# A change to a kernel

A Trainium2 kernel in raw Bass. Each change is traced through the code before it is run; then its result is given, and at the end why.

## The inputs

From the reference program:

~~~python
D_MODEL = 1024
BATCH = 1
SEQ = 1024
DEPTH = 1
DEC_BATCH = 8
DEC_SEQ = 1
PAST_LEN = 8192
PAGE_SIZE = 128
E_CONV = D_MODEL
E_POOL = D_MODEL
CONV_WIDTH = 31
CONV_BUF = CONV_WIDTH - 1
POOL_WINDOWS = (2, 4, 8, 16)
N_POOL_GROUPS = len(POOL_WINDOWS)
POOL_GROUP = E_POOL // N_POOL_GROUPS
POOL_BUF = max(POOL_WINDOWS) - 1
N_BRANCH = 2
D_IN = 3 * E_CONV + 2 * E_POOL + N_BRANCH * D_MODEL
RMS_EPS = 1e-6
LN_EPS = 1e-5
kernel_name = "conv_pool_gated_hybrid_step"
_drawn_inputs = setup_inputs
def setup_inputs(seed: int = 0) -> dict:
    key = jax.random.key(seed)
    ks = jax.random.split(key, 24)
    f32 = jnp.float32
    nrm = lambda k, s, sc: jax.random.normal(k, s, f32) * sc
    return {
        "x_prompt": nrm(ks[0], (BATCH, SEQ, D_MODEL), 1.0),
        "x_sample": nrm(ks[1], (DEC_BATCH, DEC_SEQ, D_MODEL), 1.0),
        "state_conv": nrm(ks[2], (DEPTH, DEC_BATCH, CONV_BUF, E_CONV), 1.0),
        "state_pool": nrm(ks[3], (DEPTH, DEC_BATCH, POOL_BUF, E_POOL), 1.0),
        "c_prompt": nrm(ks[4], (BATCH, D_MODEL), 1.0),
        "c_sample": nrm(ks[5], (DEC_BATCH, D_MODEL), 1.0),
        "w_ada": nrm(ks[6], (DEPTH, D_MODEL, 3 * D_MODEL), 0.5 * D_MODEL ** -0.5),
        "b_ada": nrm(ks[7], (DEPTH, 3 * D_MODEL), 0.01),
        "g_norm": 1.0 + nrm(ks[8], (DEPTH, D_MODEL), 0.02),
        "w_in": nrm(ks[9], (DEPTH, D_MODEL, D_IN), D_MODEL ** -0.5),
        "w_dw": nrm(ks[10], (DEPTH, CONV_WIDTH, E_CONV), CONV_WIDTH ** -0.5),
        "b_dw": nrm(ks[11], (DEPTH, E_CONV), 0.01),
        "ln_g": 1.0 + nrm(ks[12], (DEPTH, E_CONV), 0.02),
        "ln_b": nrm(ks[13], (DEPTH, E_CONV), 0.01),
        "w_a_out": nrm(ks[14], (DEPTH, E_CONV, D_MODEL), E_CONV ** -0.5),
        "w_grp": nrm(ks[15], (DEPTH, N_POOL_GROUPS, POOL_GROUP, POOL_GROUP), POOL_GROUP ** -0.5),
        "pool_scale": 1.0 + nrm(ks[16], (DEPTH, E_POOL), 0.1),
        "w_b_out": nrm(ks[17], (DEPTH, E_POOL, D_MODEL), E_POOL ** -0.5),
        "w_out": nrm(ks[18], (DEPTH, D_MODEL, D_MODEL), D_MODEL ** -0.5),
        "g_final": 1.0 + nrm(ks[19], (D_MODEL,), 0.02),
    }
def setup_inputs(seed=0):
    import zlib
    import numpy as np
    out = dict(_drawn_inputs(seed))
    spreads = {}
    factors = {'b_ada': 4.135,
     'g_norm': 2.839,
     'b_dw': 8.0,
     'ln_g': 8.0,
     'ln_b': 8.0,
     'pool_scale': 5.896,
     'g_final': 2.836}
    for name, (base, spread) in spreads.items():
        noise = np.random.default_rng([zlib.crc32(name.encode()), seed]).standard_normal(out[name].shape)
        drawn = base * np.exp(spread * noise) if base else spread * noise
        out[name] = __import__('jax').numpy.asarray(drawn.astype(out[name].dtype))
    for name, factor in factors.items():
        out[name] = (out[name] * factor).astype(out[name].dtype)
    return out
~~~

## The kernel

This version passes the check below. Parts that the changes do not touch are left out, as marked.

~~~python
from contextlib import ExitStack
import concourse.bass as bass
from concourse import mybir
F32 = mybir.dt.float32
F32R = mybir.dt.float32r
ACT = mybir.ActivationFunctionType
ALU = mybir.AluOpType
AX_X = mybir.AxisListType.X
P = 128
D = 1024
SEQ = 1024
NSAMP = 8
TOK = SEQ + NSAMP
CHUNKS = 3
CW = TOK // CHUNKS
KT = D // P
PAIRS = KT // 2
CONV_W = 31
CONV_BUF = CONV_W - 1
POOL_MAX = 16
POOL_BUF = POOL_MAX - 1
DOUBLINGS = 4
NMOD = 1 + NSAMP
ADA_CHUNK = 512
ADA_BLOCKS = ADA_CHUNK // P
QUAD = 32
QUADS = P // QUAD
QCOLS = TOK // QUADS
TOKBS = 4
TOKB = CW // TOKBS
RMS_EPS = 1e-6
LN_EPS = 1e-5
HALF = TOK // 2
HALVES = (slice(0, HALF), slice(HALF, TOK))
QW = HALF // 2
KH = KT // 2
FORM_COLS = KH * P
FIRST_JOBS = [("glu_gate", 0), ("glu_gate", 1), ("glu_value", 0), ("glu_value", 1)]
JOB_B = len(FIRST_JOBS)
JOB_A = JOB_B + KT
JOB_OUT = JOB_A + KT
JOBS = JOB_OUT + KT
PAIR_ORDER = [
# ... lines 44 to 48 left out
N = len(PAIR_ORDER)
PAIR_OF = {pair: n for n, pair in enumerate(PAIR_ORDER)}
MIX_IN = {3: (0, 0), 4: (0, 1), 10: (1, 0), 11: (1, 1), 16: (2, 0), 17: (2, 1), 23: (3, 0), 24: (3, 1)}
FIRST_PAIR_BLOCK = len(FIRST_JOBS)
MAIN_B = FIRST_PAIR_BLOCK + 2 * N
MIX_WIDTH = 2 * P
STORED = {"conv_z": "silu_z", "merge_a": "sig_a", "merge_b": "sig_b"}
STORES = [n for n, (kind, _) in enumerate(PAIR_ORDER) if kind in STORED]
W_IN_PART = {"glu_value": 0, "glu_gate": 1, "conv_z": 2, "pool_in": 3, "pool_z": 4, "merge_a": 5, "merge_b": 6}
def item_table():
    items = [(form, 0) for form in ("P1", "P5", "P6", "P2", "P7")]
    for n in range(1, N):
        items += [("P1", n), ("P3", n - 1), ("P6", n), ("P4", n - 1), ("P7", n)]
        if n in MIX_IN:
            items += [("MIX", n), ("P2", n), ("P5", n)]
        else:
            items += [("P5", n), ("P2", n)]
    return items + [("P4", N - 1), ("P3", N - 1)]
ITEMS = item_table()
LAST = len(ITEMS)
AT = {item: q for q, item in enumerate(ITEMS)}
SUM_OF = {"P5": 0, "P6": 1, "P7": 2, "P3": 3}
T_OF = {"P6": 0, "P7": 1, "P5": 2, "P4": 3}
# ... lines 72 to 84 left out
ACT_OUT = act_output_table()
def pool_step_table():
    steps = {}
    for g in range(PAIRS):
        slot = AT["P3", PAIR_OF["pool_in", g]] + 2
        for x in range(2):
            for level in range(g + 1):
                steps[slot] = (g, x, level)
                slot += 1
            steps[slot] = (g, x, "out")
            slot += 1
    return steps
POOL_STEPS = pool_step_table()
POOL_OUT_AT = {(g, x): slot for slot, (g, x, step) in POOL_STEPS.items() if step == "out"}
POOL_HI_AT = {slot + 1: gx for gx, slot in POOL_OUT_AT.items()}
POOL_LO_AT = {slot + 3: gx for gx, slot in POOL_OUT_AT.items()}
SLOT_COST = 2745
LAG = 1500
COST = {"lo": 580, "half": 680, "tap": 1165, "first_tap": 1900, "last_tap": 2270, "level": 1130, "out": 2100, "pool_lo": 1150, "mix": 1370}
def value_slots(form):
    return [-2] + [AT[form, PAIR_OF["glu_value", g]] for g in range(1, PAIRS)]
GV_AT = {"P3": value_slots("P3"), "P4": value_slots("P4")}
# ... lines 107 to 147 left out
TAPS, REST_TAPS = tap_table()
Y_STORE_AT = {max(slot for slot in TAPS if (g, 0) in TAPS[slot] or (g, 1) in TAPS[slot]) + 7: g for g in range(PAIRS - 1)}
def later(form, kind, slots):
    return {(AT[form, PAIR_OF[kind, g]] if (kind, g) in PAIR_OF else 0) + slots: g for g in range(PAIRS)}
MEAN_AT = {3 * 9 + 1: 0, 3 * 9 + 2: 1, 3 * 12 + 1: 2, 3 * 12 + 2: 3}
TAP0_AT = {GV_AT[form][g] + 2: (g, x) for g in range(PAIRS) for x, form in enumerate(("P3", "P4")) if (g, x) != (0, 0)}
CONV_STORE_AT = later("P3", "glu_value", 9)
CONV_EXT_AT = later("P4", "glu_value", 14)
POOL_STORE_AT = later("P3", "pool_in", 10)
POOL_EXT_AT = {POOL_OUT_AT[g, 1] + 9: g for g in range(PAIRS)}
B_STORE_AT = {AT["MIX", n] + 9: gx for n, gx in MIX_IN.items()}
WARM_SUMS = 14
WARM_TILE = 1
WARM_SPREAD = 5
WARM_ADA = 2
WARM_TURN = 3
WARM_FIRST = 4
WARM_FINAL = 6
SUMS_0_AT = 5
SUMS_1_AT = 6
SPREAD_AT = 3
OUT_PARTS = [(0, 0, 4), (0, 4, KT), (1, 0, 4), (1, 4, KT), (2, 0, 2), (2, 2, 4), (2, 4, 6), (2, 6, KT)]
B_HI = [0, 1, 2, 3, 8, 9, 10, 11]
B_LO = [4, 5, 6, 7, 12, 13, 14, 15]
N_PAR = CONV_W + 2
N_POOLC = DOUBLINGS + 1 + 2 * POOL_MAX
def lo_count(s):
    return 2 + s + 1 if s < JOB_B else s + 1
def raw_count(s):
    return 16 * (s // 2 + 1) if s < JOB_B else 16 * (s // 2)
def build(nc, t):
    with ExitStack() as ctx:
        base = (nc.sbuf_base + 31) // 32 * 32
        def at(name, shape, dt, offset):
            return nc.alloc_sbuf_tensor_at(name, [P] + shape, dt, offset=offset)
        ROW = TOK * 4
        zone_h = base
        zone_g = zone_h + 2 * KT * ROW
        zone_b = zone_g + 2 * KT * ROW
        zone_rest = zone_b + KT * ROW + 448
        hr = at("hr", [2 * KT, TOK], F32R, zone_h)
        hf = at("hf", [2 * KT, TOK], F32, zone_h)
        gr = at("gr", [2 * KT, TOK], F32R, zone_g)
        gf = at("gf", [2 * KT, TOK], F32, zone_g)
# ... lines 192 to 197 left out
        def place(name, shape, dt):
            size = 4
            for n in shape:
                size *= n
            o = cursor[0]
            cursor[0] += (size + 31) // 32 * 32
            return at(name, shape, dt, o)
# ... lines 205 to 249 left out
        G_NORM, LN_G, LN_B, G_FINAL = range(4)
        ps8 = ctx.enter_context(nc.psum_tensor("ps8", [P, 8, 512], F32))
        ps = ps8[:, 0:6, :].rearrange("p (s c) t -> p s c t", s=2)
        aux = ps8[:, 6:8, :]
        def ps_job(s):
            return ps[:, s % 2, :, 0:CW]
        def bank_a(n):
            return ps8[:, n % 2 * 2:n % 2 * 2 + 2, 0:QW]
        bank_b = ps8[:, 4:6, 0:QW]
        bank_c = ps8[:, 6:8, 0:QW]
        def halves(ap):
            return ap.rearrange("p (c t) -> p c t", c=2)
        def row_of(n, x):
            kind = PAIR_ORDER[n][0]
            if kind == "glu_gate":
                return sig[:, x, :]
            if kind == "glu_value":
                return conv_u[:, x, CONV_BUF:CONV_BUF + TOK]
            if kind == "pool_in":
                return pool_u[:, x, POOL_MAX:POOL_MAX + TOK]
            return stage_lo[:, x, :] if kind == "pool_z" else stage_hi[:, x, :]
        def ring(q):
            if q >= LAST:
                s, half = (q - LAST) % 2, (q - LAST) // 2
                cols_ = slice(half * FORM_COLS, (half + 1) * FORM_COLS)
                return w_hi[:, s, cols_], w_lo[:, s, cols_]
            if q < 2:
                cols_ = slice(q * FORM_COLS, (q + 1) * FORM_COLS)
                return w_hi[:, 0, cols_], w_lo[:, 0, cols_]
            return hr[:, q % 4, HALF:HALF + FORM_COLS], hr[:, KT + q % 4, HALF:HALF + FORM_COLS]
        def item_columns(q):
            return MIX_WIDTH if q < LAST and ITEMS[q][0] == "MIX" else FORM_COLS
        ada_bank = [ps[:, 1, 0, :], aux[:, 1, :], aux[:, 0, :], aux[:, 1, :]]
        x_sums = aux[:, 0, 0:QCOLS]
        rstd_bank = [ps[:, 0, 0, 0:QCOLS], ps[:, 0, 1, 0:QCOLS], ps[:, 0, 2, 0:QCOLS], ps[:, 1, 2, 0:QCOLS]]
        def by_chunk(ap):
            return ap.rearrange("p (c t) -> p c t", c=CHUNKS)
        def cols(c):
            return slice(c * CW, (c + 1) * CW)
        def sem(name):
            return ctx.enter_context(nc.semaphore(name))
        c_loaded = sem("c_loaded")
        small_loaded = sem("small_loaded")
        par_loaded = sem("par_loaded")
        x_loaded = [sem(f"x_loaded{i}") for i in range(4)]
        ada_loaded = [[sem(f"ada_loaded{i}_{half}") for half in range(2)] for i in range(4)]
        gate_loaded = sem("gate_loaded")
        raw_full = [sem("raw_full0"), sem("raw_full1")]
        first_half_loaded = [sem("first_half_loaded0"), sem("first_half_loaded1")]
        raw_loaded = [sem(f"raw_loaded{i}") for i in range(4)]
        ext_conv_loaded = sem("ext_conv_loaded")
        ext_pool_loaded = sem("ext_pool_loaded")
        b_loaded = [sem(f"b_loaded{i}") for i in range(6)]
        sigb_loaded = [sem(f"sigb_loaded{i}") for i in range(4)]
# ... lines 304 to 311 left out
        out_stored = sem("out_stored")
# ... lines 313 to 391 left out
        f_spread = sem("f_spread")
        x_new_scaled = sem("x_new_scaled")
        y_out_ready = sem("y_out_ready")
# ... lines 395 to 397 left out
        def _(sp):
# ... lines 399 to 402 left out
            for q in range(4):
                for half in range(2):
                    k = slice(half * KT // 2, (half + 1) * KT // 2)
                    sp.dma_start(ada_raw[:, q, k, :], t["w_ada"][q][:, k, :]).then_inc(ada_loaded[q][half], 16)
                if q == 0:
                    for s in range(2):
# ... lines 409 to 411 left out
            def load_ext_conv(g):
                sp.dma_start(ext_conv[:, :, 0:CONV_BUF, :], t["state_conv"][:, 2 * g:2 * g + 2]).then_inc(ext_conv_loaded, 16)
            def load_ext_pool(g):
                sp.dma_start(ext_pool[:, :, 0:POOL_BUF, :], t["state_pool"][:, 2 * g:2 * g + 2]).then_inc(ext_pool_loaded, 16)
# ... lines 416 to 420 left out
            def store_y(g):
                for x in range(2):
                    sp.wait_ge(conv_done, 2 * g + x + 1)
                sp.dma_start(t["y_conv"][:, 2 * g:2 * g + 2], conv_y[:]).then_inc(y_free, 16)
# ... lines 425 to 452 left out
            for q in range(LAST):
# ... lines 454 to 463 left out
                elif form == "P1":
                    sp.dma_start(raw4[:, q % 4, :], t["w_main"][m0][:, lower]).then_inc(raw_loaded[q % 4], 16)
                elif form == "P2":
                    sp.dma_start(raw4[:, q % 4, :], t["w_main"][m0][:, upper]).then_inc(raw_loaded[q % 4], 16)
                elif form == "P4":
                    sp.dma_start(raw4[:, q % 4, :], t["w_main"][m0 + 1][:, upper]).then_inc(raw_loaded[q % 4], 16)
                else:
                    sp.wait_ge(sum_added[n // 2 % 2], 64 * (n // 4 + 1))
                    sp.dma_start(raw4[:, q % 4, :], t["w_sums"][n, SUM_OF[form]]).then_inc(raw_loaded[q % 4], 16)
            def load_b(e):
                sp.dma_start(gf[:, B_LO[e]:B_LO[e] + 1, :], t["b"][:, e:e + 1]).then_inc(b_loaded[e], 16)
            def load_first_b(s, half):
                q = LAST + 2 * half + s
                sp.wait_ge(item_lo, q - 3)
                sp.dma_start(raw4[:, q % 4, :], t["w_main"][MAIN_B + s][:, (lower, upper)[half]]).then_inc(raw_loaded[q % 4], 16)
            load_first_b(0, 0)
            for x in range(2):
# ... lines 481 to 492 left out
            def load_main(s):
                if s < JOB_B + 4:
                    sp.wait_ge(item_lo, LAST + 4)
                else:
                    sp.wait_ge(w_lo_done, lo_count(s - 2))
                sp.dma_start(w_raw[:, s % 2, :], t["w_main"][MAIN_B + s - JOB_B]).then_inc(raw_full[s % 2], 16)
# ... lines 499 to 501 left out
            for k in range(2, 4):
                sp.wait_ge(stage_free[k], 16 * len(STORES))
            sp.dma_start(hf[:, KT:KT + 2, :], t["sig_b"][:, 0:2]).then_inc(sigb_loaded[0], 16)
            store_y(PAIRS - 1)
            sp.wait_ge(c12_out, N)
# ... lines 507 to 509 left out
            for n in range(4):
                if n == 3:
                    sp.wait_ge(y_free, 16 * PAIRS)
                rows = slice(2 * n, 2 * n + 2)
                sp.dma_start(bf[:, rows, :], t["y_conv"][:, rows]).then_inc(y_loaded[n], 16)
            for n in range(1, 4):
                rows = slice(2 * n, 2 * n + 2)
                sp.dma_start(hf[:, KT + 2 * n:KT + 2 * n + 2, :], t["sig_b"][:, rows]).then_inc(sigb_loaded[n], 16)
            load_main(JOB_B + 4)
            load_main(JOB_B + 5)
            sp.wait_ge(y_sq_summed, KT - 1)
            sp.dma_start(hf[:, 0:KT, :], t["silu_z"]).then_inc(siluz_loaded, 16)
            for s in range(JOB_B + 6, JOB_A + 2):
                load_main(s)
            sp.wait_ge(pe_done, JOB_A)
            sp.dma_start(gf[:, KT:KT + 2, :], t["sig_a"][:, 0:2]).then_inc(siga_loaded[0], 16)
            sp.dma_start(gate_raw[:], t["w_ada"][4]).then_inc(gate_loaded, 16)
            load_main(JOB_A + 2)
            sp.dma_start(gf[:, KT + 2:2 * KT, :], t["sig_a"][:, 2:KT]).then_inc(siga_loaded[1], 16)
            load_main(JOB_A + 3)
            load_main(JOB_A + 4)
            sp.wait_ge(gate_done, 1)
            sp.dma_start(gate_raw[:], t["w_ada"][5]).then_inc(gate_loaded, 16)
            for s in range(JOB_A + 5, JOB_OUT + 3):
                load_main(s)
            sp.wait_ge(pe_done, JOB_OUT)
            sp.dma_start(hf[:, 0:2, :], t["x_t"][:, 0:2]).then_inc(xres_loaded[0], 16)
            load_main(JOB_OUT + 3)
            sp.dma_start(hf[:, 2:KT, :], t["x_t"][:, 2:KT]).then_inc(xres_loaded[1], 16)
            for s in range(JOB_OUT + 4, JOBS):
                load_main(s)
            for n, (c, m0, m1) in enumerate(OUT_PARTS):
                sp.wait_ge(y_out_ready, n + 1)
                sp.dma_start(t["y"][:, m0:m1, cols(c)], hf[:, KT + m0:KT + m1, cols(c)]).then_inc(out_stored, 16)
            sp.wait_ge(out_stored, 16 * len(OUT_PARTS))
            sp.wait_ge(conv_state_stored, 32 * PAIRS)
            sp.wait_ge(pool_state_stored, 32 * PAIRS)
        def sum_inputs(c):
            first = FIRST_PAIR_BLOCK + 4 * c
            tiles0, tiles1 = (t["w_main"][first + x:first + 4:2].rearrange("a p c -> p a c") for x in range(2))
            return tiles0[:, :, 0:FORM_COLS], tiles0[:, :, FORM_COLS:], tiles1[:, :, 0:FORM_COLS], tiles1[:, :, FORM_COLS:]
        def sum_output(c, n):
            return t["w_sums"][2 * c:2 * c + 2, n].rearrange("a p c -> p a c")
        @block.gpsimd
        def _(pool):
            nc.gpsimd.memset(c_act[:], 0.0).then_inc(c_padded, 1)
            nc.gpsimd.memset(ones[:], 1.0 / D)
            nc.gpsimd.memset(eps[:, 0:1], RMS_EPS)
            nc.gpsimd.memset(row_mean[:], 0.0)
            nc.gpsimd.memset(eps[:, 1:2], LN_EPS).then_inc(ones_ready, 1)
            def add_row(r):
                pool.wait_ge(y_free, 16 * (r // 2 + 1))
                if r:
                    pool.wait_ge(mean_added, 16 * r)
                pool.dma_start(row_mean[:], t["y_conv"][:, r, :], accum_op=ALU.add).then_inc(mean_added, 16)
# ... lines 565 to 605 left out
        def _(pe):
            def modulation_product(bank, k, w):
                quad = slice(k % QUADS * QUAD, (k % QUADS + 1) * QUAD)
                return nc.tensor.matmul(bank[quad, :], c_act[:, k, :], w[:, k, :], start=(k < QUADS), stop=(k >= KT - QUADS),
                                        tile_position=(0, k % QUADS * QUAD))
            def modulation_turn(bank, rows):
                for j in range(ADA_BLOCKS):
                    last = nc.tensor.matmul(bank[:, j * NMOD:(j + 1) * NMOD], rows[:, j * P:(j + 1) * P], pick[:], start=True, stop=True)
                return last
            def keep_warm(n):
                for _ in range(n):
                    nc.tensor.matmul(ps[:, 1, 1, 0:P], ones[:], ones[:], start=True, stop=True)
            def ada(q):
# ... lines 619 to 624 left out
                for half in range(2):
                    pe.wait_ge(ada_loaded[q][half], 16)
                    for k in range(half * KT // 2, (half + 1) * KT // 2):
                        last = modulation_product(ada_bank[q], k, ada_raw[:, q, :, :])
# ... lines 629 to 632 left out
            def turn(q):
                pe.wait_ge(ada_rows_ready, q + 1)
                modulation_turn(ada_bank[q], ada_rows[:, q % 2, :]).then_inc(ada_turned, 1)
            def square_sums(e):
                for g in range(QUADS):
                    quad = slice(g * QUAD, (g + 1) * QUAD)
                    last = nc.tensor.matmul(x_sums[quad, :], ones[:, 0:QUAD], hf[:, e, g * QCOLS:(g + 1) * QCOLS],
                                            start=(e == 0), stop=(e == KT - 1), tile_position=(0, g * QUAD))
                return last
            def spread_rstd():
                pe.wait_ge(x_inverse_ready, 1)
                for g in range(QUADS):
                    nc.tensor.matmul(rstd_bank[g], eye[:, g * QUAD:g * QUAD + 1].broadcast_to([P, P]), x_rstd,
                                     start=True, stop=True).then_inc(x_spread, 1)
            def token_sums(out, row, done):
                nc.tensor.matmul(out, ones[:], row, start=True, stop=True).then_inc(done, 1)
            pe.wait_ge(ones_ready, 1)
            keep_warm(WARM_SUMS)
# ... lines 651 to 657 left out
            pe.wait_ge(small_loaded, 64)
            def k_step(s_par, k, w_cols, rhs_hi, rhs_lo, n_k, chunks=range(CHUNKS)):
                wh = w_hi[:, s_par, w_cols]
                wl = w_lo[:, s_par, w_cols]
                for c in chunks:
                    out = ps[:, s_par, c, 0:CW]
                    nc.tensor.matmul(out, wh, rhs_hi[:, cols(c)], start=(k == 0), stop=False)
                    nc.tensor.matmul(out, wh, rhs_lo[:, cols(c)], start=False, stop=False)
                for c in chunks:
                    last = nc.tensor.matmul(ps[:, s_par, c, 0:CW], wl, rhs_hi[:, cols(c)], start=False, stop=(k == n_k - 1))
                return last
            def h_step(i, k):
                return k_step(i % 2, k, slice(k * P, (k + 1) * P), hr[:, k, :], hr[:, KT + k, :], KT)
            def first_job(s):
                pe.wait_ge(w_lo_done, lo_count(s))
                pe.wait_ge(act_evac, s - 1)
                for k in range(KT):
                    last = h_step(s, k)
                last.then_inc(pe_done, 1)
            together = KT - 3
            def first_steps(k, jobs=(0, 1)):
                if k == 0:
                    pe.wait_ge(w_lo_done, 2)
                if k == KT // 2:
                    pe.wait_ge(w_lo_done, 4)
                pe.wait_ge(h_lo_done, k + 1)
                for i in jobs:
                    h_step(i, k)
# ... lines 686 to 727 left out
            def t_product(q, bank, form, start=False):
                j = T_OF[form]
                if q == AT[form, 0]:
                    pe.wait_ge(t_lo_done, j + 1)
                block_product(q, bank, tr[:, j, 0], tr[:, j, 1], start=start).then_inc(item_done, 1)
# ... lines 733 to 773 left out
            def job(s_par, hi, lo, after_k=None, before_k=None):
                for k in range(KT):
                    if before_k:
                        before_k(k)
                    last = k_step(s_par, k, slice(k * P, (k + 1) * P), hi[k], lo[k], KT)
                    if after_k:
                        after_k(k)
                last.then_inc(pe_done, 1)
            b_hi = [gr[:, k, :] for k in B_HI]
            b_lo = [gr[:, k, :] for k in B_LO]
            def mean_third(k):
                if k == KH:
                    pe.wait_ge(mean_ready, 1)
                    token_sums(aux[:, 0, 0:CW], row_mean[:, cols(2)], mean_done)
            def var_sums(k):
                if k == 2:
                    pe.wait_ge(y_sq_summed, KT - 1)
                    pe.wait_ge(mean_ready, CHUNKS)
                    for c in range(2):
                        token_sums(aux[:, c, 0:CW], sq_sum[:, cols(c)], y_var_done)
                if k == 4:
                    pe.wait_ge(y_std_ready, 1)
                    token_sums(aux[:, 0, 0:CW], sq_sum[:, cols(2)], y_var_done)
            def job_pairs(first, count, hi, lo):
                for s in range(first, first + count):
                    pe.wait_ge(w_lo_done, lo_count(s))
                    pe.wait_ge(dve_evac, s - 1 - JOB_B)
                    job(s % 2, hi, lo)
            def b_step(s, k):
                return k_step(s % 2, k, slice(k * P, (k + 1) * P), b_hi[k], b_lo[k], KT)
# ... lines 804 to 829 left out
            def single(s, hi, lo, before_k=None):
                pe.wait_ge(w_lo_done, lo_count(s))
                pe.wait_ge(dve_evac, s - 1 - JOB_B)
                job(s % 2, hi, lo, before_k=before_k)
            def gate_chunk(n):
                pe.wait_ge(gate_loaded, 16 * (n + 1))
                for k in range(KT):
                    last = modulation_product(aux[:, n, :], k, gate_raw)
                last.then_inc(gate_done, 1)
            def gate_turn(n):
                pe.wait_ge(gate_rows_ready, n + 1)
                modulation_turn(aux[:, n, :], gate_rows).then_inc(gate_turned, 1)
            single(JOB_A, a_hi, a_lo, before_k=lambda k: pe.wait_ge(a_lo_done, k + 1))
            job_pairs(JOB_A + 1, 2, a_hi, a_lo)
# ... lines 844 to 848 left out
            gate_turn(1)
            single(JOB_A + 5, a_hi, a_lo)
            job_pairs(JOB_A + 6, 2, a_hi, a_lo)
            m_hi, m_lo = [gr[:, k, :] for k in range(KT)], [gr[:, KT + k, :] for k in range(KT)]
            single(JOB_OUT, m_hi, m_lo, before_k=lambda k: pe.wait_ge(m_lo_done, k + 1))
            job_pairs(JOB_OUT + 1, 4, m_hi, m_lo)
            single(JOB_OUT + 5, m_hi, m_lo)
            def token_columns(c, rows):
                for b in range(TOKBS):
                    for n, row in enumerate(rows):
                        t0 = c * CW + b * TOKB
                        last = nc.tensor.matmul(aux[0:TOKB, c % 2, b:b + 1], row[:, t0:t0 + TOKB], ones[:, 0:1],
                                                start=(n == 0), stop=(n == len(rows) - 1))
                last.then_inc(f_var_done, 1)
            def spread(c):
                pe.wait_ge(f_inverse_ready, c)
                for b in range(TOKBS):
                    column = tok_rstd[0:TOKB, c * TOKBS + b:c * TOKBS + b + 1]
                    last = nc.tensor.matmul(aux[:, c % 2, b * TOKB:(b + 1) * TOKB], column.broadcast_to([TOKB, P]),
                                            eye[0:TOKB, 0:TOKB], start=True, stop=True)
                last.then_inc(f_spread, 1)
            def last_product(c, s, after_k={}):
                if c == 0:
                    pe.wait_ge(w_lo_done, lo_count(s))
                    pe.wait_ge(dve_evac, s - 1 - JOB_B)
                for k in range(KT):
                    last = k_step(s % 2, k, slice(k * P, (k + 1) * P), m_hi[k], m_lo[k], KT, chunks=[c])
                    if k in after_k:
                        after_k[k]()
                last.then_inc(pe_done, 1)
            def sums_0():
                pe.wait_ge(x_new_summed, 1)
                token_sums(aux[:, 0, 0:CW], sq_sum[:, cols(0)], f_var_done)
            def sums_1():
                pe.wait_ge(x_new_summed, 2)
                token_columns(1, [sq_sum])
            last_product(0, JOBS - 2)
            last_product(0, JOBS - 1)
            last_product(1, JOBS - 2, {SUMS_0_AT: sums_0})
# ... lines 888 to 893 left out
            pe.wait_ge(x_new_summed, 3)
            pe.wait_ge(x_new_squared, KT - 2 + 2 * CHUNKS)
            token_columns(2, [sq_sum, bf[:, KT - 1, :]])
            spread(2)
        @block.scalar
        def _(act):
            def split_hi(slot, n, loaded):
                act.wait_ge(raw_full[slot], loaded)
                nc.scalar.activation(w_hi[:, slot, 0:n], w_raw[:, slot, 0:n], ACT.Copy).then_inc(w_hi_done, 1)
# ... lines 903 to 909 left out
            def ada_out(q):
                act.wait_ge(ada_done, q + 1)
                if q >= 2:
                    act.wait_ge(ada_turned, q - 1)
                nc.scalar.activation(ada_rows[:, q % 2, :], ada_bank[q], ACT.Copy).then_inc(ada_rows_ready, 1)
            def h_hi(e):
                q, j = e // 2, e % 2
                act.wait_ge(h_scaled, e + 1)
                nc.scalar.activation(hr[:, e, 0:SEQ], bf[:, e, 0:SEQ], ACT.Identity, bias=mod[:, q, j, 0:1]).then_inc(h_hi_done, 1)
                if j == 0:
                    act.wait_ge(h_samples_ready, q + 1)
                    nc.scalar.activation(hr[:, e:e + 2, SEQ:TOK], bf[:, e:e + 2, SEQ:TOK], ACT.Copy).then_inc(h_samples_hi, 1)
            def h_full(e):
                act.wait_ge(h_lo_done, e + 1)
                nc.scalar.activation(bf[:, e, 0:SEQ], bf[:, e, 0:SEQ], ACT.Identity, bias=mod[:, e // 2, e % 2, 0:1]).then_inc(h_full_done, 1)
            def first_split(s, half):
                n = slice(half * KT * P // 2, (half + 1) * KT * P // 2)
                act.wait_ge((raw_full if half else first_half_loaded)[s], 16)
                nc.scalar.activation(w_hi[:, s, n], w_raw[:, s, n], ACT.Copy).then_inc(w_hi_done, 1)
            for e in range(KT):
                act.wait_ge(x_loaded[e // 2], 16)
                nc.scalar.activation(hf[:, e, :], bf[:, e, :], ACT.Square).then_inc(x_squared, 1)
            first_split(0, 0)
            act.wait_ge(x_var_done, 1)
# ... lines 934 to 954 left out
            def evac_first(s):
                act.wait_ge(pe_done, s + 1)
                nc.scalar.activation(by_chunk(stage_hi[:, s, :]), ps_job(s), ACT.Sigmoid).then_inc(act_evac, 1)
            def tap0(g, x):
                if g == 0:
                    act.wait_ge(par_loaded, 32)
                    act.wait_ge(u_ready, x + 1)
                else:
                    act.wait_ge(u_ready, 4 * g + 2)
                    act.wait_ge(c11_out if x == 0 else c21_out, PAIR_OF["glu_value", g] + 1)
                    act.wait_ge(y_free, 16 * g)
                nc.scalar.activation(conv_y[:, x, 0:SEQ], conv_u[:, x, 0:SEQ], ACT.Identity, bias=par_all[:, g, x, CONV_W:CONV_W + 1],
                                     scale=par_all[:, g, x, 0:1]).then_inc(tap0_done, 1)
            def item_split(q):
                n = item_columns(q)
                if q < 2:
                    act.wait_ge(pe_done, 3)
                elif q < 6:
                    act.wait_ge(pe_done, 4)
                elif q < LAST:
                    act.wait_ge(item_done, q - 3)
                else:
                    act.wait_ge(item_done, AT["MIX", max(MIX_IN)] + 1)
                act.wait_ge(raw_loaded[q % 4], 16 * (q // 4 + 1))
                nc.scalar.activation(ring(q)[0][:, 0:n], raw4[:, q % 4, 0:n], ACT.Copy).then_inc(item_hi, 1)
# ... lines 980 to 991 left out
            FUNC = {"glu_gate": ACT.Sigmoid, "merge_a": ACT.Sigmoid, "merge_b": ACT.Sigmoid, "pool_z": ACT.Silu, "conv_z": ACT.Silu,
                    "pool_in": ACT.Copy}
            def row_free(n, x):
                kind, g = PAIR_ORDER[n]
                if kind == "pool_in" and g:
                    act.wait_ge(pool_state_stored, 32 * g)
                if kind == "pool_z":
                    if g:
                        act.wait_ge(stage_free[x], 16 * g)
                if kind in STORED and n != STORES[0]:
                    act.wait_ge(stage_free[2 + x], 16 * STORES.index(n))
            def c12_function(n):
                act.wait_ge(c12_out, n + 1)
                row = row_of(n, 0)[:, HALVES[1]]
                nc.scalar.activation(row, row, FUNC[PAIR_ORDER[n][0]]).then_inc(act_out, 1)
            def c22_function(n):
                act.wait_ge(c22_out, n + 1)
                row = row_of(n, 1)[:, HALVES[1]]
                nc.scalar.activation(row, row, FUNC[PAIR_ORDER[n][0]]).then_inc(act_out, 1)
            def store_tile(n, x):
                kind, g = PAIR_ORDER[n]
                act.wait_ge(act_out, ACT_OUT["C12" if x == 0 else "C21", n])
                act.dma_start(t[STORED[kind]][:, 2 * g + x:2 * g + x + 1], stage_hi[:, x:x + 1, :]).then_inc(stage_free[2 + x], 16)
            def b_split_hi(e):
                if e < 6:
                    act.wait_ge(b_loaded[e], 16)
                    nc.scalar.activation(gr[:, B_HI[e], :], gf[:, B_LO[e], :], ACT.Copy).then_inc(b_hi_done, 1)
                else:
                    act.wait_ge(mix_out, 2 * PAIRS)
                    nc.scalar.activation(gr[:, B_HI[e], :], stage_lo[:, e - 6, :], ACT.Copy).then_inc(b_hi_done, 1)
# ... lines 1022 to 1080 left out
            def split_for(s):
                if s + 2 < JOBS:
                    act.wait_ge(pe_done, s + 1)
                    split_hi(s % 2, KT * P, raw_count(s + 2))
            for c in range(CHUNKS):
                act.wait_ge(mean_done, c + 1)
                nc.scalar.activation(row_mean[:, cols(c)], aux[:, c % 2, 0:CW], ACT.Copy).then_inc(mean_ready, 1)
            for e in range(KT):
                if e == 2:
# ... lines 1090 to 1092 left out
                act.wait_ge(y_centred, e + 1)
                nc.scalar.activation(hf[:, e, :], bf[:, e, :], ACT.Square).then_inc(y_squared, 1)
            split_for(JOB_B + 2)
            for c in range(CHUNKS):
                act.wait_ge(y_var_done, c + 1)
                nc.scalar.activation(row_rstd[:, cols(c)], aux[:, c % 2, 0:CW], ACT.Sqrt, bias=eps[:, 1:2]).then_inc(y_std_ready, 1)
            def silu_y(e):
                act.wait_ge(y_normed, e + 1)
                nc.scalar.activation(bf[:, e, :], bf[:, e, :], ACT.Silu, bias=vecs[:, LN_B, e:e + 1],
                                     scale=vecs[:, LN_G, e:e + 1]).then_inc(y_silu, 1)
# ... lines 1103 to 1113 left out
            for m in range(KT):
                if m in (3, 4):
                    n = m - 3
                    act.wait_ge(gate_done, n + 1)
                    nc.scalar.activation(gate_rows[:], aux[:, n, :], ACT.Copy).then_inc(gate_rows_ready, 1)
                split_for(JOB_A + m)
                act.wait_ge(m_full, m + 1)
                nc.scalar.activation(gr[:, m, :], hf[:, KT + m, :], ACT.Copy).then_inc(m_hi_done, 1)
            def final_square(n, m, t0, t1):
                row = hf[:, KT + m, t0:t1]
                act.wait_ge(x_new_ready, n + 1)
                nc.scalar.activation(bf[:, m, t0:t1], row, ACT.Square).then_inc(x_new_squared, 1)
                act.wait_ge(x_new_squared, n + 1)
                nc.scalar.activation(row, row, ACT.Copy, scale=vecs[:, G_FINAL, m:m + 1]).then_inc(x_new_scaled, 1)
# ... lines 1128 to 1130 left out
            for c in range(CHUNKS):
# ... lines 1132 to 1134 left out
                if c == 0:
                    nc.scalar.activation(row_rstd[:, cols(c)], aux[:, 0, 0:CW], ACT.Sqrt, bias=eps[:, 0:1]).then_inc(f_std_ready, 1)
                else:
                    nc.scalar.activation(tok_rstd[0:TOKB, c * TOKBS:(c + 1) * TOKBS], aux[0:TOKB, c % 2, 0:TOKBS], ACT.Sqrt,
                                         bias=eps[0:TOKB, 0:1]).then_inc(f_std_ready, 1)
        @block.vector
        def _(dve):
            v = nc.vector
            links = [0]
            def link(ins):
                links[0] += 1
                ins.then_inc(dve_chain, 1)
                dve.wait_ge(dve_chain, links[0])
            def split_lo(slot, n, count):
                dve.wait_ge(w_hi_done, count)
                v.tensor_tensor(w_lo[:, slot, 0:n], w_raw[:, slot, 0:n], w_hi[:, slot, 0:n].bitcast(F32), ALU.subtract).then_inc(w_lo_done, 1)
            def wide(ap, n):
                return ap.unsqueeze(2).broadcast_to([P, ap.shape[1], n])
            def modulation(q):
                dve.wait_ge(ada_turned, q + 1)
                link(v.tensor_tensor(mod[:, q, :, :], ada_bank[q][:, 0:ADA_BLOCKS * NMOD].rearrange("p (j n) -> p j n", j=ADA_BLOCKS),
                                     wide(ada_b[:, q, :], NMOD), ALU.add))
                link(v.scalar_tensor_tensor(out=mod[:, q, 2:4, :], in0=mod[:, q, 2:4, :], scalar=1.0,
                                                in1=wide(vecs[:, G_NORM, 2 * q:2 * q + 2], NMOD), op0=ALU.add, op1=ALU.mult))
                dve.sem_inc(ada_mod_done, 1)
            def first_split(s, half):
                n = slice(half * KT * P // 2, (half + 1) * KT * P // 2)
                dve.wait_ge(w_hi_done, 2 * half + s + 1)
                v.tensor_tensor(w_lo[:, s, n], w_raw[:, s, n], w_hi[:, s, n].bitcast(F32), ALU.subtract).then_inc(w_lo_done, 1)
            dve.wait_ge(x_std_ready, 1)
# ... lines 1165 to 1171 left out
            def h_samples(q):
                xs = bf[:, 2 * q:2 * q + 2, SEQ:TOK]
                link(v.tensor_tensor(xs, xs, mod[:, q, 2:4, 1:NMOD], ALU.mult))
                link(v.tensor_tensor(xs, xs, row_rstd[:, SEQ:TOK].unsqueeze(1).broadcast_to([P, 2, NSAMP]), ALU.mult))
                v.tensor_tensor(xs, xs, mod[:, q, 0:2, 1:NMOD], ALU.add).then_inc(h_samples_ready, 1)
            def h_tile(e):
                q, j = e // 2, e % 2
                xp = bf[:, e, 0:SEQ]
                v.scalar_tensor_tensor(out=xp, in0=xp, scalar=mod[:, q, 2 + j, 0:1], in1=row_rstd[:, 0:SEQ], op0=ALU.mult, op1=ALU.mult).then_inc(h_scaled, 1)
            def h_lo(e):
                q, j = e // 2, e % 2
                if j == 0:
                    dve.wait_ge(h_samples_hi, q + 1)
                    v.tensor_tensor(hr[:, KT + e:KT + e + 2, SEQ:TOK], bf[:, e:e + 2, SEQ:TOK], hr[:, e:e + 2, SEQ:TOK].bitcast(F32), ALU.subtract)
                dve.wait_ge(h_hi_done, e + 1)
                v.scalar_tensor_tensor(out=hr[:, KT + e, 0:SEQ], in0=bf[:, e, 0:SEQ], scalar=mod[:, q, j, 0:1], in1=hr[:, e, 0:SEQ].bitcast(F32),
                                       op0=ALU.add, op1=ALU.subtract).then_inc(h_lo_done, 1)
# ... lines 1189 to 1217 left out
            def t_lo(j):
                dve.wait_ge(t_hi_done, j + 1)
                v.tensor_tensor(tr[:, j, 1], tf[:, j, 1], tr[:, j, 0].bitcast(F32), ALU.subtract).then_inc(t_lo_done, 1)
            def state_column(kind, g, x):
                if kind == "glu_value":
                    dve.wait_ge(ext_conv_loaded, 16 * (g + 1))
                    link(v.tensor_copy(ext_conv[:, x, CONV_BUF, :], conv_u[:, x, CONV_BUF + SEQ:CONV_BUF + TOK]))
                if kind == "pool_in":
                    dve.wait_ge(ext_pool_loaded, 16 * (g + 1))
                    link(v.tensor_copy(ext_pool[:, x, POOL_BUF, :], pool_u[:, x, POOL_MAX + SEQ:POOL_MAX + TOK]))
                dve.sem_inc(u_ready, 1)
            def first_value(x):
                s = 2 + x
                dve.wait_ge(pe_done, s + 1)
                dve.wait_ge(act_evac, x + 1)
                v.tensor_tensor(by_chunk(conv_u[:, x, CONV_BUF:CONV_BUF + TOK]), ps_job(s), by_chunk(stage_hi[:, x, :]), ALU.mult).then_inc(glu_evac, 1)
                dve.wait_ge(glu_evac, x + 1)
                state_column("glu_value", 0, x)
            def item_lo_part(q):
                n = item_columns(q)
                dve.wait_ge(item_hi, q + 1)
                hi, lo = ring(q)
                v.tensor_tensor(lo[:, 0:n], raw4[:, q % 4, 0:n], hi[:, 0:n].bitcast(F32), ALU.subtract).then_inc(item_lo, 1)
            def row_free(n, x):
                kind, g = PAIR_ORDER[n]
                if kind == "glu_value" and g:
                    dve.wait_ge(conv_state_stored, 32 * g)
                if kind == "pool_in" and g:
                    dve.wait_ge(pool_state_stored, 32 * g)
                if kind == "pool_z":
                    if g:
                        dve.wait_ge(stage_free[x], 16 * g)
                if kind in STORED and n != STORES[0]:
                    dve.wait_ge(stage_free[2 + x], 16 * STORES.index(n))
            def results(slot):
# ... lines 1253 to 1255 left out
                if form == ("P5" if n else "P7"):
# ... lines 1257 to 1259 left out
                    row = row_of(n, 1)[:, second]
                    v.scalar_tensor_tensor(out=halves(row), in0=bank_c, scalar=-1.0, in1=halves(u3[:]), op0=ALU.mult, op1=ALU.subtract).then_inc(c22_out, 1)
                    if kind in ("glu_value", "pool_in"):
                        dve.wait_ge(c22_out, n + 1)
# ... lines 1264 to 1281 left out
                if form == "P2" and kind == "glu_value":
                    dve.wait_ge(item_done, slot)
                    row_free(n, 0)
                    dve.wait_ge(act_out, ACT_OUT["C11", n - 1])
                    v.tensor_tensor(halves(row_of(n, 0)[:, first]), bank_b, halves(sig[:, 0, first]), ALU.mult).then_inc(c11_out, 1)
                if form == "P4" and kind == "glu_value":
                    dve.wait_ge(item_done, slot)
                    dve.wait_ge(act_out, ACT_OUT["C21", n - 1])
                    v.scalar_tensor_tensor(out=halves(row_of(n, 1)[:, first]), in0=bank_a(n), scalar=-1.0, in1=halves(sig[:, 1, first]),
                                           op0=ALU.mult, op1=ALU.mult).then_inc(c21_out, 1)
                if form == "MIX":
                    g, x = MIX_IN[n]
# ... lines 1294 to 1326 left out
            def pool_lo(g, x):
                dve.wait_ge(p_hi_done, g * 2 + (x + 1))
                v.tensor_tensor(pool_p[:, 2 + x, :], sig[:, x, :], pool_p[:, x, :].bitcast(F32), ALU.subtract).then_inc(p_lo_done, 1)
            tap_no = [0, 0]
            tap_link = [0, 0]
            def conv_samples(g, x):
                ys = conv_y[:, x, SEQ:TOK]
                link(v.tensor_tensor(prod[:], ext_conv[:, x, :, :], wide(par_all[:, g, x, 0:CONV_W], NSAMP), ALU.mult))
                link(v.tensor_reduce(ys, prod[:].rearrange("p k s -> p s k"), AX_X, ALU.add))
                link(v.tensor_scalar(ys, ys, par_all[:, g, x, CONV_W:CONV_W + 1], None, ALU.add))
                dve.sem_inc(samples_done, 1)
# ... lines 1338 to 1361 left out
            def b_split_lo(e):
                dve.wait_ge(b_hi_done, e + 1)
                full = gf[:, B_LO[e], :] if e < 6 else stage_lo[:, e - 6, :]
                v.tensor_tensor(gr[:, B_LO[e], :], full, gr[:, B_HI[e], :].bitcast(F32), ALU.subtract).then_inc(b_lo_done, 1)
# ... lines 1366 to 1393 left out
            def split_for(s):
                if s + 2 < JOBS:
                    split_lo(s % 2, KT * P, lo_count(s + 2))
            def merge_b(m):
                s = JOB_B + m
                dve.wait_ge(pe_done, s + 1)
                dve.wait_ge(sigb_loaded[m // 2], 16)
                row = hf[:, KT + m, :]
                v.tensor_tensor(by_chunk(row), ps_job(s), by_chunk(row), ALU.mult).then_inc(dve_evac, 1)
            dve.wait_ge(mean_ready, CHUNKS)
            for e in range(KT):
                dve.wait_ge(y_loaded[e // 2], 16)
# ... lines 1406 to 1412 left out
            for e in range(1, KT):
                dve.wait_ge(y_squared, e + 1)
                v.tensor_tensor(sq_sum, hf[:, 0, :] if e == 1 else sq_sum, hf[:, e, :], ALU.add).then_inc(y_sq_summed, 1)
                dve.wait_ge(y_sq_summed, e)
            merge_b(2)
# ... lines 1418 to 1429 left out
            for e in range(KT):
                dve.wait_ge(y_silu, e + 1)
                v.tensor_tensor(full_a, bf[:, e, :], hf[:, e, :], ALU.mult).then_inc(a_full, 1)
                if e in (1, 3, 5):
                    merge_b(4 + e // 2)
# ... lines 1435 to 1440 left out
            for m in range(KT):
# ... lines 1442 to 1444 left out
                t_row, m_row = gf[:, KT + m, :], hf[:, KT + m, :]
                v.tensor_tensor(by_chunk(t_row), ps_job(s), by_chunk(t_row), ALU.mult).then_inc(dve_evac, 1)
                dve.wait_ge(dve_evac, s + 1 - JOB_B)
                v.tensor_tensor(m_row, t_row, m_row, ALU.add).then_inc(m_full, 1)
# ... lines 1449 to 1456 left out
            def new_x(m, c0, c1):
                gate = mod[:, 4 + m // 4, m % 4, :]
                for c in range(c0, c1):
                    w = min(CW, SEQ - c * CW)
                    last = v.scalar_tensor_tensor(out=hf[:, KT + m, c * CW:c * CW + w], in0=ps[:, (JOB_OUT + m) % 2, c, 0:w],
                                                  scalar=gate[:, 0:1], in1=hf[:, m, c * CW:c * CW + w], op0=ALU.mult, op1=ALU.add)
                if c1 == CHUNKS:
                    xs = hf[:, KT + m, SEQ:TOK]
                    link(v.tensor_tensor(xs, ps[:, (JOB_OUT + m) % 2, CHUNKS - 1, CW - NSAMP:CW], gate[:, 1:NMOD], ALU.mult))
                    last = v.tensor_tensor(xs, xs, hf[:, m, SEQ:TOK], ALU.add)
                return last
# ... lines 1468 to 1477 left out
                    link(v.tensor_tensor(sq_sum, bf[:, 0, :] if m == 1 else sq_sum, bf[:, m, :], ALU.add))
            def last_x(c, m):
                n = 2 * c + m - (KT - 2)
                dve.wait_ge(pe_done, JOBS - 2 + n + 1)
                new_x(m, c, c + 1).then_inc(x_new_ready, 1)
            def last_sum(c, tiles):
                for m in tiles:
                    dve.wait_ge(x_new_squared, 2 * c + m + 1)
                    ins = v.tensor_tensor(sq_sum[:, cols(c)], sq_sum[:, cols(c)], bf[:, m, cols(c)], ALU.add)
                    if m != tiles[-1]:
                        link(ins)
                ins.then_inc(x_new_summed, 1)
            def inverse(c):
                dve.wait_ge(f_std_ready, c + 1)
                column = tok_rstd[0:TOKB, c * TOKBS:(c + 1) * TOKBS]
                v.reciprocal(column, column).then_inc(f_inverse_ready, 1)
            parts = iter(OUT_PARTS)
            def norm(rstd):
                c, m0, m1 = next(parts)
                dve.wait_ge(x_new_scaled, KT + 2 * c)
                rows = hf[:, KT + m0:KT + m1, cols(c)]
                v.tensor_tensor(rows, rows, rstd.unsqueeze(1).broadcast_to([P, m1 - m0, CW]), ALU.mult).then_inc(y_out_ready, 1)
            last_two = [KT - 2, KT - 1]
            last_x(0, KT - 2)
            last_x(0, KT - 1)
            last_sum(0, last_two)
            dve.wait_ge(f_std_ready, 1)
            link(v.reciprocal(row_rstd[:, cols(0)], row_rstd[:, cols(0)]))
            last_x(1, KT - 2)
            norm(row_rstd[:, cols(0)])
            last_x(1, KT - 1)
            last_sum(1, last_two)
            norm(row_rstd[:, cols(0)])
            last_x(2, KT - 2)
            inverse(1)
            last_sum(2, [KT - 2])
            dve.wait_ge(f_spread, 1)
            norm(aux[:, 1, 0:CW])
            last_x(2, KT - 1)
            norm(aux[:, 1, 0:CW])
            inverse(2)
            dve.wait_ge(f_spread, 2)
            for _ in range(4):
                norm(aux[:, 0, 0:CW])
def kernel(**inputs):
    import numpy as np
    import concourse.bacc as bacc
    from concourse.bass_utils import run_bass_kernel_spmd
    a = {k: np.asarray(v) for k, v in inputs.items()}
    cat = np.concatenate
    def channel_major(x):
        return x.T.reshape(KT, P, -1).transpose(1, 0, 2)
    def column_blocks(w, width=P):
        k, n = w.shape
        return w.reshape(k // P, P, n // width, width).transpose(2, 1, 0, 3).reshape(n // width, P, -1)
    w_in = {kind: column_blocks(a["w_in"][0][:, part * D:(part + 1) * D]) for kind, part in W_IN_PART.items()}
    main = [w_in[kind][x] for kind, x in FIRST_JOBS] + [w_in[kind][2 * g + x] for kind, g in PAIR_ORDER for x in range(2)]
    main = cat([np.stack(main), column_blocks(a["w_b_out"][0]), column_blocks(a["w_a_out"][0]), column_blocks(a["w_out"][0])])
    mix = cat([column_blocks(a["w_grp"][0][g]) for g in range(PAIRS)])
    w_ada, b_ada = a["w_ada"][0], a["b_ada"][0]
    order = [np.arange(part * D + 2 * q * P, part * D + (2 * q + 2) * P) for q in range(PAIRS) for part in (0, 1)]
    order = cat(order + [np.arange(2 * D, 3 * D)])
    ada = column_blocks(w_ada[:, order], ADA_CHUNK).reshape(6, P, KT, ADA_CHUNK)
    ada_b = b_ada[order].reshape(6, ADA_BLOCKS, P).transpose(2, 0, 1)
    def column(x):
        return x.reshape(KT, P).T
    par = cat([a["w_dw"][0], a["b_dw"], a["pool_scale"]])
# ... lines 1545 to 1552 left out
    def state(x):
        return x.transpose(2, 1, 0).reshape(KT, P, x.shape[1], NSAMP).transpose(1, 0, 2, 3)
    sent = {
# ... lines 1556 to 1558 left out
        "pick": np.tile(np.eye(QUAD, NMOD, dtype=np.float32), (QUADS, 1)),
# ... lines 1560 to 1566 left out
    t = {k: nc.dram_tensor(k, v.shape, F32, kind="ExternalInput").ap() for k, v in sent.items()}
    outs = {"y": [P, KT, TOK], "conv_p": [P, KT, CONV_BUF], "conv_s": [P, KT, CONV_BUF, NSAMP],
            "pool_p": [P, KT, POOL_BUF], "pool_s": [P, KT, POOL_BUF, NSAMP]}
    for k, shape in outs.items():
        t[k] = nc.dram_tensor(k, shape, F32, kind="ExternalOutput").ap()
    for k in ("y_conv", "sig_a", "sig_b", "silu_z", "b"):
        t[k] = nc.dram_tensor(k, [P, KT, TOK], F32, kind="Internal").ap()
    t["w_sums"] = nc.dram_tensor("w_sums", [N, 4, P, FORM_COLS], F32, kind="Internal").ap()
    build(nc, t)
    r = run_bass_kernel_spmd(nc, [sent], core_ids=[0]).results[0]
    def rows(x):
        return x.transpose(2, 1, 0).reshape(x.shape[2], D)
    y = rows(r["y"])
# ... lines 1580 to 1583 left out
~~~

## The check

Each version is built for the chip and then run in the instruction-level simulator with its race detector on. The run must end, and the outputs must be finite and agree with the reference within bounds. A version can fail by a data race, a semaphore race, a deadlock, NaN or inf, wrong values, a read of memory that it has not written, or a refusal by the build. The simulator fills memory that was never written with NaN and refuses most reads of bytes that still belong to an earlier tile.

## Change 1, to the kernel above

~~~diff
--- before.py
+++ after.py
@@ -166,7 +166,7 @@
 SUMS_0_AT = 5
 SUMS_1_AT = 6
 SPREAD_AT = 3
-OUT_PARTS = [(0, 0, 4), (0, 4, KT), (1, 0, 4), (1, 4, KT), (2, 0, 2), (2, 2, 4), (2, 4, 6), (2, 6, KT)]
+OUT_PARTS = [(c, m, 0, CW) for c in range(CHUNKS - 1) for m in (0, 4)] + [(CHUNKS - 1, m, t, t + CW // 2) for t in (0, CW // 2) for m in (0, 4)]
 B_HI = [0, 1, 2, 3, 8, 9, 10, 11]
 B_LO = [4, 5, 6, 7, 12, 13, 14, 15]
 N_PAR = CONV_W + 2
@@ -282,6 +282,10 @@
         ada_bank = [ps[:, 1, 0, :], aux[:, 1, :], aux[:, 0, :], aux[:, 1, :]]
         x_sums = aux[:, 0, 0:QCOLS]
         rstd_bank = [ps[:, 0, 0, 0:QCOLS], ps[:, 0, 1, 0:QCOLS], ps[:, 0, 2, 0:QCOLS], ps[:, 1, 2, 0:QCOLS]]
+        def spread_half(c, half):
+            if half and c == CHUNKS - 1:
+                return ps[:, 0, 0, 0:CW // 2]
+            return aux[:, c % 2, half * CW // 2:(half + 1) * CW // 2]
         def by_chunk(ap):
             return ap.rearrange("p (c t) -> p c t", c=CHUNKS)
         def cols(c):
@@ -538,9 +542,10 @@
             sp.dma_start(hf[:, 2:KT, :], t["x_t"][:, 2:KT]).then_inc(xres_loaded[1], 16)
             for s in range(JOB_OUT + 4, JOBS):
                 load_main(s)
-            for n, (c, m0, m1) in enumerate(OUT_PARTS):
+            for n, (c, m, t0, t1) in enumerate(OUT_PARTS):
+                part = slice(c * CW + t0, c * CW + t1)
                 sp.wait_ge(y_out_ready, n + 1)
-                sp.dma_start(t["y"][:, m0:m1, cols(c)], hf[:, KT + m0:KT + m1, cols(c)]).then_inc(out_stored, 16)
+                sp.dma_start(t["y"][:, m:m + 4, part], hf[:, KT + m:KT + m + 4, part]).then_inc(out_stored, 16)
             sp.wait_ge(out_stored, 16 * len(OUT_PARTS))
             sp.wait_ge(conv_state_stored, 32 * PAIRS)
             sp.wait_ge(pool_state_stored, 32 * PAIRS)
@@ -864,9 +869,10 @@
                 pe.wait_ge(f_inverse_ready, c)
                 for b in range(TOKBS):
                     column = tok_rstd[0:TOKB, c * TOKBS + b:c * TOKBS + b + 1]
-                    last = nc.tensor.matmul(aux[:, c % 2, b * TOKB:(b + 1) * TOKB], column.broadcast_to([TOKB, P]),
+                    last = nc.tensor.matmul(spread_half(c, b // 2)[:, b % 2 * TOKB:(b % 2 + 1) * TOKB], column.broadcast_to([TOKB, P]),
                                             eye[0:TOKB, 0:TOKB], start=True, stop=True)
-                last.then_inc(f_spread, 1)
+                    if b % 2 == 1:
+                        last.then_inc(f_spread, 1)
             def last_product(c, s, after_k={}):
                 if c == 0:
                     pe.wait_ge(w_lo_done, lo_count(s))
@@ -1493,10 +1499,10 @@
                 v.reciprocal(column, column).then_inc(f_inverse_ready, 1)
             parts = iter(OUT_PARTS)
             def norm(rstd):
-                c, m0, m1 = next(parts)
+                c, m, t0, t1 = next(parts)
                 dve.wait_ge(x_new_scaled, KT + 2 * c)
-                rows = hf[:, KT + m0:KT + m1, cols(c)]
-                v.tensor_tensor(rows, rows, rstd.unsqueeze(1).broadcast_to([P, m1 - m0, CW]), ALU.mult).then_inc(y_out_ready, 1)
+                rows = hf[:, KT + m:KT + m + 4, c * CW + t0:c * CW + t1]
+                v.tensor_tensor(rows, rows, rstd.unsqueeze(1).broadcast_to([P, 4, t1 - t0]), ALU.mult).then_inc(y_out_ready, 1)
             last_two = [KT - 2, KT - 1]
             last_x(0, KT - 2)
             last_x(0, KT - 1)
@@ -1511,14 +1517,15 @@
             last_x(2, KT - 2)
             inverse(1)
             last_sum(2, [KT - 2])
-            dve.wait_ge(f_spread, 1)
+            dve.wait_ge(f_spread, 2)
             norm(aux[:, 1, 0:CW])
             last_x(2, KT - 1)
             norm(aux[:, 1, 0:CW])
             inverse(2)
-            dve.wait_ge(f_spread, 2)
-            for _ in range(4):
-                norm(aux[:, 0, 0:CW])
+            for half in range(2):
+                dve.wait_ge(f_spread, 3 + half)
+                norm(spread_half(2, half))
+                norm(spread_half(2, half))
 def kernel(**inputs):
     import numpy as np
     import concourse.bacc as bacc
~~~

### Trace

1. The diff, hunk by hunk.
- `OUT_PARTS`: tuples become (c, m, t0, t1), with four rows implied.
- `spread_half(c, half)`: a new PSUM view. It is half of `aux[:, c % 2]`, except that (2, 1) gives `ps[:, 0, 0, 0:CW // 2]`, which is bank 0 of `ps8`.
- Sync store loop: it unpacks the new tuples and stores `hf` rows `KT + m` to `KT + m + 4` over `part`.
- `spread(c)`: the matmul destination goes through `spread_half`, and `f_spread` rises at b = 1 and b = 3.
- `norm`: new indices and a broadcast to `[P, 4, t1 - t0]`.
- Vector tail: waits on `f_spread` become 2, then 3 and 4, and the last two pairs of norms use the two halves.

2. Does the new table cover the output once? CW = 1032 / 3 = 344, CW // 2 = 172 and TOKB = 86. The first comprehension gives (0,0,0,344), (0,4,0,344), (1,0,0,344), (1,4,0,344). The second has `t` as its outer loop and gives (2,0,0,172), (2,4,0,172), (2,0,172,344), (2,4,172,344). That is eight parts, and every row and column of each chunk appears once. The names CHUNKS and CW are module globals defined earlier. `16 * len(OUT_PARTS)` is 128, and eight stores each add 16 to `out_stored`, so the final wait is met.

3. Does the number and order of `norm` calls match the table? The vector stream calls norm with `row_rstd[:, cols(0)]` twice (parts 0, 1, width 344), then with `aux[:, 1, 0:CW]` twice (parts 2, 3, width 344). The loop then calls it with `spread_half(2, 0)` twice (parts 4, 5, width 172) and with `spread_half(2, 1)` twice (parts 6, 7, width 172). All eight have matching widths. Each scale is [P, w], becomes [P, 1, w] by `unsqueeze(1)`, and broadcasts to [P, 4, w], the shape of `rows`. In parts 2 to 7 one input is SBUF and one is PSUM. The Trainium skill's PSUM page allows VectorE one PSUM tensor input, and the output goes to SBUF, so the operand set is legal.

4. Does each half hold the right tokens? In `spread(2)`, b = 0 writes `spread_half(2, 0)[:, 0:86]` and b = 1 writes `[:, 86:172]`, from columns 8 and 9 of `tok_rstd`. Those are tokens 688 to 859. b = 2 writes `ps[:, 0, 0, 0:86]` and b = 3 writes `[:, 86:172]`, tokens 860 to 1031. Parts 6 and 7 start at 2 * 344 + 172 = 860. The match is exact. For c = 1 the expression `half * CW // 2` is 0 and then 172, and the end is 172 and then 344, so the four blocks fill `aux[:, 1, 0:344]` as a contiguous row, which is what `norm(aux[:, 1, 0:CW])` reads.

5. Do the semaphore counts agree? The visible consumers use spread for c = 1 and c = 2 only; chunk 0 takes its reciprocal in `row_rstd`. `spread(1)` raises `f_spread` to 1 at b = 1 and 2 at b = 3; `spread(2)` raises it to 3 and 4. The increment sits inside the loop, on the matmul just issued. The vector waits are 2, then `3 + half` = 3 and 4. All increments come from TensorE, and matmuls complete in program order, so value 2 means all of chunk 1 and value 3 means both blocks of the first half. The call of `spread(1)` lies in omitted lines 888 to 893. The old wait for 1 needed one such call before `spread(2)`, and that call now yields 2.

6. Is bank 0 free when `spread(2)` reaches b = 2? JOBS = 28, so JOBS - 2 = 26 has parity 0 and JOBS - 1 = 27 has parity 1. `last_product(0, 26)` writes `ps[:, 0, 0]` with `chunks=[0]`. A product of job 26 on chunk 1 or 2 writes `ps[:, 0, 1]` or `ps[:, 0, 2]`, and job 27 writes `ps[:, 1, c]`. `keep_warm` writes `ps[:, 1, 1, 0:P]`, another bank. So the last printed writer of bank 0 is the chunk 0 product of job 26, and its reader is `last_x(0, KT - 2)`, where `new_x(6, 0, 1)` reads `ps[:, 0, 0, 0:344]`.

7. Is that read ordered before the new write, beyond mere issue order? `new_x(6, 0, 1)` raises `x_new_ready`. `final_square` waits for it and raises `x_new_squared`; `last_sum` waits for that and raises `x_new_summed`. TensorE waits `pe.wait_ge(x_new_summed, 3)` and `x_new_squared` at 12 before `token_columns(2)`. `spread(2)` also has `pe.wait_ge(f_inverse_ready, 2)`. The read has therefore completed through a semaphore chain before bank 0 is overwritten. The write-after-write against the chunk 0 product is within TensorE, in order.

8. Can a bank collision occur now that DVE starts on half 0 while TensorE is still writing half 1? After `f_spread` reaches 3, DVE reads `aux[:, 0, 0:172]`, which is `ps8` bank 6. TensorE's b = 2 and b = 3 write bank 0. The banks differ, so these do not collide under the skill's bank by quadrant rule. Had half 1 stayed in `aux[:, 0]` they would have shared a bank, which is the case the special branch of `spread_half` avoids. For c = 1 both halves share bank 7, but DVE waits for 2, after both. Reads of bank 7 by parts 2 and 3 can overlap `token_columns(2)` in bank 6, again different.

9. Does b = 0 of `spread(2)` overwrite live data in bank 6? `token_columns(2)` left column sums in `aux[0:86, 0, 0:4]`. The ScalarE Sqrt reads them and raises `f_std_ready` to 3; `inverse(2)` waits for 3 and raises `f_inverse_ready` to 2, which `spread(2)` waits for. That closes it. Each spread matmul has `start=True, stop=True`, so the bit clearing over a bank leaves the data of the neighbouring block in place, and nothing accumulates. Columns 172 to 343 of bank 6 are no longer written for chunk 2, and no norm reads them: parts 6 and 7 read bank 0.

10. Are `hf` rows ready, and are the stores safe? Parts 4 to 7 wait `x_new_scaled` for 8 + 4 = 12, which is all six early tiles plus two per chunk, so all eight rows of chunk 2 are scaled. Store n waits `y_out_ready` n + 1, and the norms raise it in table order. While store 4 reads columns 688 to 859 of rows 8 to 11, norm 6 writes columns 860 to 1031 of those rows: disjoint bytes. Source and destination of each DMA are both [128, 4, w]; a run is 688 bytes for the narrow parts.

11. Can the new waits form a cycle? `spread(2)` needs only `inverse(2)`, which precedes the waits for 3 and 4 on the vector queue. `spread(1)` needs `inverse(1)`, which precedes the wait for 2. No TensorE instruction between b = 1 and b = 3 waits. Lines 1128 to 1134 on ScalarE are omitted; nothing printed makes them depend on `f_spread`.

12. No fault was found. The riskiest new access is the TensorE write to `ps[:, 0, 0, 0:172]`, closed by `pe.wait_ge(f_inverse_ready, c)` with c = 2 behind the chain from `last_x(0, KT - 2)`. The next is the overlap of norms 4 and 5 with that write, closed by the different bank. The forecast is that the version runs to its end with correct outputs.

Verdict before the run: it passes the check (chance of passing: 93 in 100).

### Result

The version passed the check. It also gave the right result on a Trainium2 chip.

## Why change 1 passed

A near version failed with a data race:

~~~text
PsumBankConflict: PSUM bank conflict (core 0): DVE READ(ps8) and the earlier PE WRITE(ps8) both use PSUM bank 6, partitions 0-31, and nothing orders them: the earlier instruction is PE instruction #6752 and engine DVE is only synchronized with PE instructions through #6750.
Prior Instruction I-8270 :  PE Matmult out=[dt.float32@ps8_set+3330:[[4096, 128], [1, 86]]] in=[dt.float32@eye_84_set:[[128, 86], [1, 86]], dt.float32@tok_rstd_85_set+11:[[12, 86], [0, 128]]] start_tensor_calc=True stop_tensor_calc=True tile_size=(128, 128) tile_position=(0, 0)  update:S[f_spread]++1
[cut]
~~~

From that version to this one:

~~~diff
--- before.py
+++ after.py
@@ -283,4 +283,8 @@
         x_sums = aux[:, 0, 0:QCOLS]
         rstd_bank = [ps[:, 0, 0, 0:QCOLS], ps[:, 0, 1, 0:QCOLS], ps[:, 0, 2, 0:QCOLS], ps[:, 1, 2, 0:QCOLS]]
+        def spread_half(c, half):
+            if half and c == CHUNKS - 1:
+                return ps[:, 0, 0, 0:CW // 2]
+            return aux[:, c % 2, half * CW // 2:(half + 1) * CW // 2]
         def by_chunk(ap):
             return ap.rearrange("p (c t) -> p c t", c=CHUNKS)
@@ -866,5 +870,5 @@
                 for b in range(TOKBS):
                     column = tok_rstd[0:TOKB, c * TOKBS + b:c * TOKBS + b + 1]
-                    last = nc.tensor.matmul(aux[:, c % 2, b * TOKB:(b + 1) * TOKB], column.broadcast_to([TOKB, P]),
+                    last = nc.tensor.matmul(spread_half(c, b // 2)[:, b % 2 * TOKB:(b % 2 + 1) * TOKB], column.broadcast_to([TOKB, P]),
                                             eye[0:TOKB, 0:TOKB], start=True, stop=True)
                     if b % 2 == 1:
@@ -1499,5 +1503,5 @@
                 dve.wait_ge(x_new_scaled, KT + 2 * c)
                 rows = hf[:, KT + m:KT + m + 4, c * CW + t0:c * CW + t1]
-                v.tensor_tensor(rows, rows, rstd[:, t0:t1].unsqueeze(1).broadcast_to([P, 4, t1 - t0]), ALU.mult).then_inc(y_out_ready, 1)
+                v.tensor_tensor(rows, rows, rstd.unsqueeze(1).broadcast_to([P, 4, t1 - t0]), ALU.mult).then_inc(y_out_ready, 1)
             last_two = [KT - 2, KT - 1]
             last_x(0, KT - 2)
@@ -1521,6 +1525,6 @@
             for half in range(2):
                 dve.wait_ge(f_spread, 3 + half)
-                norm(aux[:, 0, 0:CW])
-                norm(aux[:, 0, 0:CW])
+                norm(spread_half(2, half))
+                norm(spread_half(2, half))
 def kernel(**inputs):
     import numpy as np
~~~

The easiest place to break is the early start. The vector tail now reads the first half of chunk 2's spread at `dve.wait_ge(f_spread, 3 + half)` with half 0, while TensorE may still be writing blocks b = 2 and 3. What keeps it right is `return ps[:, 0, 0, 0:CW // 2]` in `spread_half`: the second half goes to bank 0, while DVE reads bank 6.

The near version kept all four blocks in `aux[:, 0]`. Its message names a DVE read and a PE write in bank 6. The write is at `ps8_set+3330`; 3330 - 6 * 512 = 258 = 3 * 86, so it is block b = 3. DVE was synchronized through PE #6750, which fits `f_spread` reaching 3 at b = 1, two matmuls before #6752. The columns were disjoint, but the PSUM page of the Trainium skill states that bank and quadrant decide, not address, and the message agrees. In the earlier passing kernel, `f_spread` rose once per `spread` call, after b = 3, and the wait for 2 covered that write.

Bank 0 is free by then: its chunk 0 reader, `last_x(0, KT - 2)`, precedes `pe.wait_ge(x_new_summed, 3)` through the `x_new_ready` and `x_new_squared` chain. The near version on the chip: not run.

The trace in hindsight. The forecast was right. Step 8 decided it: it named the overlap of DVE's first-half read with b = 2 and 3, and the case of half 1 left in `aux[:, 0]`, which the near version's message shows failing. Steps 6 and 7 gave the other needed part, that bank 0 is free.

Step 8 has one false line: "Reads of bank 7 by parts 2 and 3 can overlap `token_columns(2)`". Part 2's norm is queued ahead of `last_x(2, KT - 1)`, whose result the wait for `x_new_squared` at 12 needs, so only part 3 can overlap. The banks differ either way.

Step 5 rested on left-out lines for the call of `spread(1)`, and step 11 for part of the ScalarE stream; the completed run settles both.

To carry over. When a PSUM result is released in halves by an earlier semaphore count, check that the blocks TensorE has still to write lie in a different bank from the half being read, and that the bank's last reader is ordered before the new write; disjoint columns in one bank are not enough.
